# A change to a kernel

A Trainium2 kernel in Tile for eight cores. Each change is traced through the code before it is run; then its result is given, and at the end why.

## The inputs

From the reference program:

~~~python
D_MODEL = 1024
BATCH = 1
SEQ = 512
DEPTH = 1
CHUNK = 64
Q_BLOCK = 128
GLA_HEADS = 4
GLA_DK = 64
GLA_DV = 128
GLA_LOWRANK = 16
GLA_TAU = 16.0
FOX_HEADS = 8
FOX_HD = 64
D_FF = 2816
CONV_W = 3
EPS = 1e-6
GLA_WIDTH = GLA_HEADS * GLA_DV
FOX_WIDTH = FOX_HEADS * FOX_HD
IN_SPLITS = (GLA_HEADS * GLA_DK, GLA_HEADS * GLA_DK, GLA_WIDTH, GLA_WIDTH, GLA_LOWRANK,
             FOX_WIDTH, FOX_WIDTH, FOX_WIDTH, FOX_HEADS, D_MODEL, D_MODEL)
IN_COLS = sum(IN_SPLITS)
IN_OFFSETS = tuple(int(v) for v in np.cumsum(IN_SPLITS)[:-1])
kernel_name = 'hybrid_gla_fox_convffn_block'
_drawn_inputs = setup_float32
def setup_float32(seed: int = 0) -> dict:
    key = jax.random.key(0)
    ks = jax.random.split(key, 20)
    L = DEPTH
    nrm = jax.random.normal
    return {
        'x': nrm(ks[0], (BATCH, SEQ, D_MODEL), jnp.float32),
        'norm_mix_g': 1.0 + 0.02 * nrm(ks[1], (L, D_MODEL), jnp.float32),
        'w_in': nrm(ks[2], (L, D_MODEL, IN_COLS), jnp.float32) * D_MODEL ** -0.5,
        'gla_alpha_w2': nrm(ks[3], (L, GLA_LOWRANK, GLA_HEADS * GLA_DK), jnp.float32) * GLA_LOWRANK ** -0.5,
        'gla_alpha_b': 0.1 * nrm(ks[4], (L, GLA_HEADS * GLA_DK), jnp.float32),
        'gla_out_norm_g': 1.0 + 0.02 * nrm(ks[5], (L, GLA_WIDTH), jnp.float32),
        'fox_forget_b': 3.0 + nrm(ks[6], (L, FOX_HEADS), jnp.float32),
        'fox_q_norm_g': 1.0 + 0.02 * nrm(ks[7], (L, FOX_HD), jnp.float32),
        'fox_k_norm_g': 1.0 + 0.02 * nrm(ks[8], (L, FOX_HD), jnp.float32),
        'gate_b': 0.1 * nrm(ks[9], (L, 2, D_MODEL), jnp.float32),
        'w_gla_branch': nrm(ks[10], (L, GLA_WIDTH, D_MODEL), jnp.float32) * GLA_WIDTH ** -0.5,
        'w_fox_branch': nrm(ks[11], (L, FOX_WIDTH, D_MODEL), jnp.float32) * FOX_WIDTH ** -0.5,
        'w_out': nrm(ks[12], (L, D_MODEL, D_MODEL), jnp.float32) * D_MODEL ** -0.5,
        'norm_ffn_g': 1.0 + 0.02 * nrm(ks[13], (L, D_MODEL), jnp.float32),
        'w_up': nrm(ks[14], (L, D_MODEL, 2 * D_FF), jnp.float32) * D_MODEL ** -0.5,
        'conv_w': nrm(ks[15], (L, CONV_W, D_FF), jnp.float32) * CONV_W ** -0.5,
        'conv_b': 0.02 * nrm(ks[16], (L, D_FF), jnp.float32),
        'w_down': nrm(ks[17], (L, D_FF, D_MODEL), jnp.float32) * D_FF ** -0.5,
        'norm_final_g': 1.0 + 0.02 * nrm(ks[18], (D_MODEL,), jnp.float32),
    }
def setup_float32(seed=0):
    import zlib
    import numpy as np
    out = dict(_drawn_inputs(seed))
    spreads = {}
    factors = {'norm_mix_g': 3.38,
     'gla_alpha_b': 3.805,
     'gla_out_norm_g': 8.0,
     'fox_q_norm_g': 8.0,
     'fox_k_norm_g': 8.0,
     'gate_b': 3.737,
     'norm_ffn_g': 11.284,
     'conv_b': 16.702,
     'norm_final_g': 8.444}
    for name, (base, spread) in spreads.items():
        noise = np.random.default_rng([zlib.crc32(name.encode()), seed]).standard_normal(out[name].shape)
        drawn = base * np.exp(spread * noise) if base else spread * noise
        out[name] = __import__('jax').numpy.asarray(drawn.astype(out[name].dtype))
    for name, factor in factors.items():
        out[name] = (out[name] * factor).astype(out[name].dtype)
    return out
def setup_inputs():
    return {k: jnp.asarray(v).astype(jnp.bfloat16) for k, v in setup_float32(0).items()}
~~~

## The kernel

This version passes the check below.

~~~python
import numpy as np
from concourse import bass, mybir
from concourse.libnrt import CoreAddress, get_dma_mask_from_physical, logical_to_physical_core_id
from concourse.masks import make_identity
FP = mybir.dt.float32
BF = mybir.dt.bfloat16
U8 = mybir.dt.uint8
AF = mybir.ActivationFunctionType
ALU = mybir.AluOpType
ENG = mybir.EngineType
GROUPS = [list(range(8))]
ALL8 = ("core_a", "core_b", "hbm")
PAIRS = ("core_a", "core_b")
EPS = 1e-6
FT = (128, 128, 96)
def input_shard_spec():
    return {
        "x": (None, ALL8, None),
        "gla_alpha_w2": (None, None, PAIRS),
        "gla_alpha_b": (None, PAIRS),
        "gla_out_norm_g": (None, PAIRS),
        "fox_forget_b": (None, ALL8),
        "conv_w": (None, None, ALL8),
        "conv_b": (None, ALL8),
    }
def kernel(tc, ins, outs):
    nc = tc.nc
    out = outs[0]
    act = nc.scalar.activation
    vec = nc.vector
    pool = nc.gpsimd
    mm = nc.tensor.matmul
    ld = nc.sync.dma_start
    la = nc.scalar.dma_start
    with (
        tc.sbuf_pool(name="sb", bufs=1) as sb,
        tc.psum_pool(name="ps", bufs=8) as pp,
        tc.manual_schedule(engines={ENG.PE, ENG.SP, ENG.Pool, ENG.DVE, ENG.Activation}),
    ):
        def T(name, shape, dt=BF):
            return sb.tile(shape, dt, name=name)
        def F32(cols=512, parts=128):
            t = sb.tile([128, 512], FP, name="f32", tag="f32", bufs=11)
            return t[:parts, 0:cols]
        def PS(shape=(128, 512), dt=FP):
            return pp.tile(list(shape), dt, name="bank", tag="bank")
        evx = T("evx", [128, 2, 4, 8, 64])
        evgate = T("evgate", [128, 8, 2, 64])
        evg = T("evg", [128, 8, 64])
        evs = T("evs", [64, 8, 128])
        evf = T("evf", [128, 8, 64])
        evh = T("evh", [128, 4, 8, 2, 64])
        evhg = T("evhg", [128, 8, 512])
        evr = T("evr", [128, 8, 64], FP)
        evu = [T(f"evu{i}", [128, 8, 128]) for i in range(3)]
        fin = T("fin", [128, 8, 518], mybir.dt.uint16)
        outst = T("outst", [128, 4, 2, 512])
        wrm = T("wrm", [128, 512])
        vec.memset(wrm[:], 1.0)
        nc.scalar.preload_act_table_set("natural_log_exp_and_others")
        ident = T("ident", [128, 128])
        make_identity(nc, ident[:])
        xsl = T("xsl", [64, 1024])
        ld(out=xsl[:], in_=ins["x"][0])
        cg = T("cg", [8, 128])
        nc.scalar.dma_start(out=cg[:], in_=ins["norm_mix_g"].rearrange("o (k p) -> (o k) p", p=128))
        w2d = T("w2d", [17, 64])
        la(out=w2d[0:16, :], in_=ins["gla_alpha_w2"][0])
        la(out=w2d[16:17, :], in_=ins["gla_alpha_b"][0:1, :])
        pid = nc.sync.partition_id()
        hp = pid // 2
        wi = ins["w_in"][0].rearrange("(k p) c -> p k c", p=128)
        def wload(dst, off, n):
            return ld(out=dst, in_=wi[:, :, bass.ds(off, n)])
        col = lambda a: a.rearrange("o p -> p o")
        wglr = T("wglr", [128, 8, 16])
        wff = T("wff", [128, 8, 65])
        wgv = T("wgv", [128, 8, 128])
        wgqk = T("wgqk", [128, 8, 128])
        wfqk = T("wfqk", [128, 8, 128])
        wgr = T("wgr", [128, 8, 128])
        wgt = T("wgt", [128, 8, 256])
        c1 = T("c1", [128, 3])
        cgate = T("cgate", [128, 2])
        c2 = T("c2", [12, 128])
        c2a = T("c2a", [8, 128])
        pmask = T("pmask", [128, 3], FP)
        par = np.zeros((2, 128, 3), np.float32)
        par[0, 0:64, 0] = 1.0
        par[1, 64:128, 0] = 1.0
        par[0, :, 1] = 1.0
        par[1, :, 2] = 1.0
        ptab = nc.inline_tensor(par, name="parity")
        ld(out=wglr[:], in_=wi[:, :, 1536:1552])
        wload(wfqk[:, :, 0:64], pid * 64 + 1552, 64)
        wload(wfqk[:, :, 64:128], pid * 64 + 2064, 64)
        ld(out=c1[:, 0:1], in_=ins["fox_forget_b"][0:1, :].to_broadcast([128, 1]))
        ld(out=c1[0:64, 1:2], in_=col(ins["fox_q_norm_g"]))
        ld(out=c1[64:128, 1:2], in_=col(ins["fox_k_norm_g"]))
        ld(out=c1[:, 2:3], in_=col(ins["gla_out_norm_g"]))
        wfb = T("wfb", [128, 4, 1024])
        wgb = T("wgb", [128, 4, 1024])
        wo = T("wo", [128, 8, 1024])
        vec.memset(c2[:], 0.0)
        wu = T("wu", [128, 8, 2, 352])
        def load_rest(first):
            gated(wload(wff[:, :, 1:65], pid * 64 + 2576, 64), first)
            wload(wff[:, :, 0:1], pid + 3088, 1)
            wload(wgqk[:, :, 0:64], hp * 64, 64)
            wload(wgqk[:, :, 64:128], hp * 64 + 256, 64)
            wload(wgv[:], hp * 128 + 512, 128)
            ld(out=pmask[:], in_=ptab[bass.ds(pid % 2, 1), :, :].rearrange("o p f -> (o p) f"))
            wload(wgr[:], hp * 128 + 1024, 128)
            ld(out=cgate[:], in_=ins["gate_b"][0].rearrange("g c -> (g c)")[bass.ds(pid * 256, 256)].rearrange("(i p) -> p i", p=128))
            wload(wgt[:], pid * 256 + 3096, 256)
            ld(out=c2a[:], in_=ins["norm_ffn_g"].rearrange("o (k p) -> (o k) p", p=128))
            ld(out=wfb[:], in_=ins["w_fox_branch"][0].rearrange("(k p) c -> p k c", p=128))
            load_wgb(0)
            load_wgb(1)
        def load_wgb(h):
            return ld(out=wgb[:, 2 * h:2 * h + 2], in_=ins["w_gla_branch"][0].rearrange("(k p) c -> p k c", p=128)[:, 2 * h:2 * h + 2])
        def load_c2():
            for i in range(3):
                ld(out=c2[3 * i:3 + 3 * i, :FT[i]], in_=ins["conv_w"][0, :, i * 128:i * 128 + FT[i]])
                ld(out=c2[9 + i:10 + i, :FT[i]], in_=ins["conv_b"][:, i * 128:i * 128 + FT[i]])
        def load_wo(q):
            return ld(out=wo[:, 2 * q:2 * q + 2], in_=ins["w_out"][0].rearrange("(k p) c -> p k c", p=128)[:, 2 * q:2 * q + 2])
        def load_wu(j):
            wuv = ins["w_up"][0].rearrange("(k p) c -> p k c", p=128)
            return ld(out=wu[:, :, j, :], in_=wuv[:, :, bass.ds(pid * 352 + j * 2816, 352)])
        wd = T("wd", [128, 3, 8, 512])
        wdv = ins["w_down"][0].rearrange("(r f) c -> f r c", r=8)
        gz = T("gz", [128, 512])
        def load_gz():
            ld(out=gz[:], in_=ins["norm_final_g"].rearrange("(o c) -> o c", o=1)[:, bass.ds((pid % 2) * 512, 512)].to_broadcast([128, 512]))
        def gated(i, first):
            tc.add_manual_dep(i.ins, first.ins.name, mybir.DependencyInfo(mybir.DependencyClass.Sync, mybir.DependencyReason.DATA), reason="dma turn")
        def load_wd(i, first):
            gated(ld(out=wd[:FT[i], i], in_=wdv[i * 128:i * 128 + FT[i], :, bass.ds((pid % 2) * 512, 512)]), first)
        pc = T("pc", [128, 4], FP)
        vec.memset(pc[:, 0:1], EPS)
        vec.memset(pc[0:64, 1:2], 1.0)
        vec.memset(pc[64:128, 1:2], -1.0)
        vec.memset(pc[0:64, 2:3], float(np.log(0.125)))
        vec.memset(pc[64:128, 2:3], 0.0)
        epsc = pc[:, 0:1]
        ones = T("ones", [128, 128])
        vec.memset(ones[:], 1.0)
        blk2 = T("blk2", [128, 128])
        vec.memset(blk2[:], 0.0)
        vec.memset(blk2[0:64, 0:64], 1.0)
        vec.memset(blk2[64:128, 64:128], 1.0)
        zer = T("zer", [128, 128])
        vec.memset(zer[:], 0.0)
        scb = T("scb", [128, 2, 128])
        vec.memset(scb[:], 0.0)
        glrT = T("glrT", [17, 256])
        vec.memset(glrT[:], 1.0)
        gmf = T("gmf", [128, 128])
        pool.affine_select(gmf[:], blk2[:], [[1, 128]], ALU.is_ge, 0.0, base=0, channel_multiplier=-1)
        um = T("um", [128, 128])
        pool.affine_select(um[:], ones[:], [[1, 128]], ALU.is_ge, 0.0, base=0, channel_multiplier=-1)
        tri = T("tri", [128, 128])
        pool.affine_select(tri[:], zer[:], [[-1, 128]], ALU.is_ge, 1e30, base=0, channel_multiplier=1)
        ublk = T("ublk", [128, 128], FP)
        vec.tensor_scalar(ublk[:], gmf[:], -1.0 / 16, None, op0=ALU.mult)
        gm = T("gm", [128, 2, 128], U8)
        vec.tensor_copy(gm[:], gmf[:].unsqueeze(1).to_broadcast([128, 2, 128]))
        cgf = T("cgf", [128, 8], FP)
        c2f = T("c2f", [128, 12], FP)
        g2f = T("g2f", [128, 8], FP)
        s3 = lambda a: a.rearrange("p (s t) -> p s t", t=64)
        kb = lambda c: c.unsqueeze(2).to_broadcast([128, c.shape[1], 64])
        shared = [evx[:], evgate[:], evg[:], evs[:], evf[:], evh[:], evr[:], fin[:]] + [e[:] for e in evu]
        with (
            tc.collective(replica_groups=GROUPS, shared_outs=shared, sems=19) as cc,
        ):
            def bcast(i, dst, src, **kw):
                inc = cc.remote_dma_broadcast_einops(dst, src, remote_sem=cc.sems[i], **kw)
                cc.wait_inc(cc.sems[i], inc, acquire=[dst])
            def a2a(i, dst, src):
                bcast(i, dst, src, rearrange="R p S f -> S p R f")
            def ag(i, dst, src):
                bcast(i, dst, src, repeat="R p f -> S p R f")
            def warm(n, cols=512):
                p = PS()
                for _ in range(n):
                    mm(p[:, 0:cols], lhsT=wrm[:, 0:128], rhs=wrm[:, 0:cols], start=True, stop=True)
            warm(5)
            pcg = PS([128, 8], BF)
            nc.tensor.transpose(pcg[:], cg[:], ident[0:8, 0:8])
            warm(3)
            st = T("st", [64, 4], FP)
            junk = T("junk", [64, 2, 512])
            act(junk[:, 0], xsl[:, 0:512], AF.Square, accum_out=st[:, 0:1])
            vec.tensor_tensor_reduce(junk[:, 1], xsl[:, 512:1024], xsl[:, 512:1024], 1.0 / 1024, 0.0, ALU.mult, ALU.add, accum_out=st[:, 1:2])
            vec.tensor_scalar(st[:, 1:2], st[:, 1:2], 1.0, EPS, op0=ALU.mult, op1=ALU.add)
            act(st[:, 2:3], st[:, 0:1], AF.Ln, bias=st[:, 1:2], scale=1.0 / 1024)
            act(st[:, 3:4], st[:, 2:3], AF.Exp, scale=-0.5)
            dgx = T("dgx", [64, 2, 64])
            vec.tensor_scalar(dgx[:, 0], ident[0:64, 0:64], st[:, 3:4], None, op0=ALU.mult)
            vec.scalar_tensor_tensor(dgx[:, 1], ident[0:64, 0:64], st[:, 3:4], dgx[:, 0], op0=ALU.mult, op1=ALU.subtract)
            vec.tensor_copy(cgf[:], pcg[:])
            hs = T("hs", [128, 2, 4, 64])
            for h in range(2):
                pt = PS([128, 4, 64])
                for k in range(4):
                    for i in range(2):
                        mm(pt[:, k, :], lhsT=xsl[:, h * 512 + k * 128:h * 512 + (k + 1) * 128], rhs=dgx[:, i], start=(i == 0), stop=(i == 1))
                hs_op = vec.tensor_tensor(hs[:, h], pt[:], kb(cgf[:, 4 * h:4 * h + 4]), op=ALU.mult)
                for q in range(2):
                    bcast((0, 1, 17, 18)[2 * h + q], evx[:, h, 2 * q:2 * q + 2], hs[:, h, 2 * q:2 * q + 2], repeat="R p k t -> S p k R t")
            load_rest(hs_op)
            pdv = nc.vector.partition_id()
            half_dve = (pdv % 2) * 256
            res_dve = (pdv % 2) * 2048 + (pdv // 2) * 256
            pxs = PS([128, 8, 64], BF)
            for k in range(8):
                nc.tensor.transpose(pxs[:, k, :], xsl[:, k * 128:(k + 1) * 128], ident[0:64, 0:64])
            ppe = nc.tensor.partition_id()
            half_pe = (ppe % 2) * 256
            even_pe = (ppe // 2) * 256
            hk = lambda k: evx[:, k // 4, k % 4].rearrange("p r t -> p (r t)")
            hkt = lambda k, t: hk(k)[:, t * 128:(t + 1) * 128]
            warm(4)
            hx = lambda k: hk(k)[:, bass.ds(half_pe, 256)]
            hxt = lambda k, t: hk(k)[:, bass.ds(half_pe + t * 128, 128)]
            def part(p, w, c0, ks, half=False, n=128):
                for k in ks:
                    mm(p[:], lhsT=w[:, k, c0:c0 + n], rhs=hx(k) if half else hk(k), start=(k == 0), stop=(k == 7))
            def proj(w, c0=0, half=False):
                p = PS([128, 256 if half else 512])
                part(p, w, c0, range(8), half)
                return p
            pg = PS([16, 256])
            pfqk = PS()
            ptf = PS([128, 4, 65])
            def tmf(ks):
                for k in ks:
                    for t in range(4):
                        mm(ptf[:, t, :], lhsT=hkt(k, t), rhs=wff[:, k, :], start=(k == 0 and t == 0), stop=(k == 7), skip_group_check=True)
            for q in range(0, 8, 2):
                part(pg, wglr, 0, range(q, q + 2), True, 16)
                part(pfqk, wfqk, 0, range(q, q + 2))
            vec.tensor_copy(glrT[0:16, :], pg[:])
            pa = PS([128, 128])
            for t in range(2):
                mm(pa[:, t * 64:(t + 1) * 64], lhsT=glrT[:, t * 128:(t + 1) * 128], rhs=w2d[:], start=True, stop=True)
            ga = F32(128)
            gb = F32(128)
            fsq = T("fsq", [128, 512])
            act(fsq[:], pfqk[:], AF.Square)
            act(ga, pa[:], AF.Abs)
            vec.tensor_scalar(gb, pa[:], 0.0, None, op0=ALU.min)
            act(ga, ga, AF.Exp, scale=-1.0)
            act(ga, ga, AF.Ln, bias=1.0)
            c1f = T("c1f", [128, 3], FP)
            vec.tensor_copy(c1f[:], c1[:])
            vec.tensor_scalar(c1f[0:64, 1:2], c1f[0:64, 1:2], -0.125, None, op0=ALU.mult)
            fb, gqk, gout = c1f[:, 0:1], c1f[:, 1:2], c1f[:, 2:3]
            nla = T("nla", [128, 2, 2, 64], FP)
            dup = lambda a: a.rearrange("p (t d) -> p t d", d=64).unsqueeze(2).to_broadcast([128, 2, 2, 64])
            vec.tensor_tensor(nla[:], dup(ga), dup(gb), op=ALU.subtract)
            xs = T("xs", [128, 8, 64])
            vec.tensor_copy(xs[:], pxs[:])
            tmf(range(6))
            pss = PS()
            mm(pss[:], lhsT=blk2[:], rhs=fsq[:], start=True, stop=True)
            tmf(range(6, 8))
            ffc = T("ffc", [128, 4], FP)
            vec.tensor_scalar(ffc[:], ptf[:, :, 0], fb, None, op0=ALU.add)
            fr = F32()
            act(fr, pss[:], AF.Ln, bias=epsc, scale=1.0 / 64)
            act(fr, fr, AF.Exp, scale=-0.5)
            qT = T("qT", [64, 512])
            kT = T("kT", [64, 512])
            vec.scalar_tensor_tensor(kT[:], pfqk[64:128, :], gqk[64:128], fr[64:128, :], op0=ALU.mult, op1=ALU.mult)
            fl = T("fl", [128, 4, 4], FP)
            fh = T("fh", [128, 4])
            flo = T("flo", [128, 4])
            act(fl[:, 0, :], ffc[:], AF.Abs)
            act(fl[:, 1, :], fl[:, 0, :], AF.Exp, scale=-1.0)
            act(fl[:, 2, :], fl[:, 1, :], AF.Ln, bias=1.0)
            vec.scalar_tensor_tensor(fl[:, 3, :], ffc[:], 0.0, fl[:, 2, :], op0=ALU.min, op1=ALU.subtract)
            vec.tensor_copy(fh[:], fl[:, 3, :])
            vec.tensor_tensor(flo[:], fl[:, 3, :], fh[:], op=ALU.subtract)
            pcu = PS([128, 256])
            for t in range(2):
                mm(pcu[:, t * 128:(t + 1) * 128], lhsT=nla[:, t].rearrange("p e d -> p (e d)"), rhs=ublk[:],
                   start=True, stop=True)
            pgqk = proj(wgqk, half=True)
            ge = F32(256)
            act(ge, pcu[:], AF.Exp, scale=pc[:, 1:2], bias=pc[:, 2:3])
            gd = T("gd", [64, 4], FP)
            act(gd[:], pcu[0:64, :].rearrange("p (n l) -> p n l", l=64)[:, :, 63], AF.Exp)
            pcB = PS()
            pof = PS([128, 4])
            hl = (fh, flo)
            for j in range(4):
                for i, f in enumerate(hl):
                    mm(pcB[:, j * 128:(j + 1) * 128], lhsT=f[:, j:j + 1].to_broadcast([128, 128]), rhs=um[:], start=(i == 0), stop=(i == 1))
            n = 0
            for j in range(3):
                for f in hl:
                    mm(pof[:, j + 1:4], lhsT=ones[:], rhs=f[:, j:j + 1].to_broadcast([128, 3 - j]), start=(n == 0), stop=(n == 5), skip_group_check=True)
                    n += 1
            off = T("off", [128, 4], FP)
            vec.tensor_copy(off[:, 1:4], pof[:, 1:4])
            vec.scalar_tensor_tensor(qT[:], pfqk[0:64, :], gqk[0:64], fr[0:64, :], op0=ALU.mult, op1=ALU.mult)
            cB = F32()
            act(cB[:, 0:128], pcB[:, 0:128], AF.Copy)
            for j in range(1, 4):
                act(cB[:, j * 128:(j + 1) * 128], pcB[:, j * 128:(j + 1) * 128], AF.Identity, bias=off[:, j:j + 1])
            qe = T("qe", [64, 256])
            ke = T("ke", [64, 256])
            vec.tensor_tensor(ke[:], pgqk[64:128, :], ge[64:128, :], op=ALU.mult)
            vec.tensor_tensor(qe[:], pgqk[0:64, :], ge[0:64, :], op=ALU.mult)
            gP = T("gP", [64, 4], FP)
            qd = T("qd", [64, 3, 64])
            qP = T("qP", [64, 4, 64])
            q3 = qe[:].rearrange("p (n l) -> p n l", l=64)
            ptg = PS([128, 2, 128])
            for k in range(8):
                for t in range(2):
                    mm(ptg[:, t, :], lhsT=hxt(k, t), rhs=wgv[:, k, :], start=(k == 0 and t == 0), stop=(k == 7), skip_group_check=True)
            tmg = T("tmg", [128, 2, 128])
            fv = T("fv", [128, 4, 64])
            vd = T("vd", [128, 4, 2, 64])
            act(fv[:], ptf[:, :, 1:65], AF.Copy)
            act(tmg[:], ptg[:], AF.Copy)
            gbf = T("gbf", [128, 2], FP)
            sendgt = T("sendgt", [128, 8, 2, 64])
            gate_op = [None]
            def gate_1(i, p):
                e = F32()
                act(e, p[:], AF.Exp, scale=-1.0, bias=gbf[:, i:i + 1])
                return e
            def gate_2(e):
                act(e, e, AF.Ln, bias=1.0)
            def gate_3(i, e):
                gate_op[0] = act(sendgt[:, :, i, :], s3(e), AF.Exp, scale=-1.0)
            lg = [F32((t + 1) * 128) for t in range(4)]
            pm = [T(f"pm{t}", [128, (t + 1) * 128]) for t in range(4)]
            pT = [T(f"pT{t}", [128, t + 1, 128]) for t in range(4)]
            dg = [T(f"dg{t}", [128, 128]) for t in range(4)]
            fs = [T(f"fs{t}", [128, 4], FP) for t in range(4)]
            sp = [None] * 4
            def qk(t):
                w = (t + 1) * 128
                sp[t] = PS([128, w])
                mm(sp[t][:], lhsT=qT[:, t * 128:w], rhs=kT[:, 0:w], start=True, stop=False, skip_group_check=True)
                mm(sp[t][:, t * 128:w], lhsT=ident[:], rhs=tri[:], start=False, stop=True, skip_group_check=True)
            def logit(t):
                w = (t + 1) * 128
                vec.tensor_tensor_reduce(lg[t], sp[t][:], cB[:, 0:w], 1.0, 3e38, ALU.add, ALU.min, accum_out=fs[t][:, 0:1])
            def expo(t):
                act(pm[t][:], lg[t], AF.Exp, scale=-1.0, bias=fs[t][:, 0:1], accum_out=fs[t][:, 2:3])
            def diag(t, e=vec):
                vec.reciprocal(fs[t][:, 3:4], fs[t][:, 2:3])
                e.tensor_scalar(dg[t][:], ident[:], fs[t][:, 3:4], None, op0=ALU.mult)
            def ptrans(t, cp=None):
                q = PS([128, t + 1, 128])
                for j in range(t + 1):
                    mm(q[:, j, :], lhsT=pm[t][:, j * 128:(j + 1) * 128], rhs=dg[t][:], start=True, stop=True)
                if cp is None:
                    act(pT[t][:], q[:], AF.Copy)
                else:
                    vec.tensor_copy(pT[t][:], q[:])
            def pv(t):
                w = (t + 1) * 128
                for j in range(t + 1):
                    mm(poT[:, t * 128:w], lhsT=vd[:, j].rearrange("p a d -> p (a d)"), rhs=pT[t][:, j, :], start=(j == 0), stop=(j == t), skip_group_check=True)
            gv = lambda t, lo=0, hi=128: tmg[lo:hi, t, :]
            pool.tensor_copy(vd[:], fv[:].unsqueeze(2).to_broadcast([128, 4, 2, 64]))
            pool.tensor_copy(gP[:, 0:1], pmask[0:64, 2:3])
            for n in range(3):
                pool.tensor_tensor(gP[:, n + 1:n + 2], gP[:, n:n + 1], gd[:, n:n + 1], op=ALU.mult)
            sendg = T("sendg", [128, 2, 256])
            pool.memset(sendg[:], 0.0)
            pool.tensor_tensor(qP[:], q3, gP[:].unsqueeze(2).to_broadcast([64, 4, 64]), op=ALU.mult)
            pool.tensor_tensor(qd[:], q3[:, 1:4], gd[:, 0:3].unsqueeze(2).to_broadcast([64, 3, 64]), op=ALU.mult)
            qk(3)
            logit(3)
            expo(3)
            pkd = PS([128, 2, 64], BF)
            for t in range(2):
                nc.tensor.transpose(pkd[:, t, :], ke[:, t * 128:(t + 1) * 128], ident[0:64, 0:64])
            ket = T("ket", [128, 2, 64])
            vec.tensor_copy(ket[:], pkd[:])
            qk(2)
            logit(2)
            expo(2)
            qk(1)
            pkv = [PS([64, 2, 128]), PS([64, 2, 128])]
            for n in range(4):
                b = (n % 2) * 64
                mm(pkv[n % 2][:, n // 2, :], lhsT=ket[b:b + 64, n // 2, :], rhs=gv(n // 2, b, b + 64), start=True, stop=True)
            qk(0)
            psc = PS([128, 2, 128])
            for t in range(2):
                mm(psc[:, t, :], lhsT=ke[:, t * 128:(t + 1) * 128], rhs=qe[:, t * 128:(t + 1) * 128], start=True, stop=True)
            R = F32(512, 64).rearrange("p (n d) -> p n d", n=4)
            Rb = T("Rb", [64, 3, 128])
            sfin = T("sfin", [64, 128])
            vec.tensor_copy(R[:, 0, :], pkv[0][:, 0, :])
            logit(1)
            expo(1)
            pgr = proj(wgr, half=True)
            diag(3)
            ptrans(3)
            logit(0)
            expo(0)
            def rstep(n):
                vec.scalar_tensor_tensor(R[:, n + 1, :], R[:, n, :], gd[:, n:n + 1], pkv[(n + 1) % 2][:, (n + 1) // 2, :], op0=ALU.mult, op1=ALU.add)
            rstep(0)
            pgt0 = PS()
            part(pgt0, wgt, 0, range(2))
            diag(2)
            ptrans(2)
            rstep(1)
            rstep(2)
            sfin_op = vec.tensor_scalar(sfin[:], R[:, 3, :], gd[:, 3:4], None, op0=ALU.mult)
            ag(10, evs[:], sfin[:])
            gated(load_wo(0), sfin_op)
            diag(1)
            part(pgt0, wgt, 0, range(2, 4))
            poT = PS()
            pv(3)
            sl = F32(256)
            act(sl, pgr[:], AF.Exp, scale=-1.0)
            act(sl, sl, AF.Ln, bias=1.0)
            ptrans(1, vec)
            part(pgt0, wgt, 0, range(4, 5))
            diag(0)
            pool.tensor_copy(Rb[:], R[:, 0:3, :])
            ptrans(0, vec)
            vec.copy_predicated(scb[:], gm[:], psc[:])
            part(pgt0, wgt, 0, range(5, 6))
            pv(2)
            pv(1)
            pv(0)
            sendf = T("sendf", [128, 512])
            sendf_op = vec.tensor_scalar(sendf[:], poT[:], pmask[:, 0:1], None, op0=ALU.mult)
            a2a(2, evf[:], s3(sendf[:]))
            gated(load_wo(1), sendf_op)
            part(pgt0, wgt, 0, range(6, 8))
            vec.tensor_scalar(gbf[:], cgate[:], -1.0, None, op0=ALU.mult)
            pog = PS([128, 256])
            for t in range(2):
                mm(pog[:, t * 128:(t + 1) * 128], lhsT=gv(t), rhs=scb[:, t, :], start=(t == 0), stop=False, skip_group_check=True)
            for n in range(1, 4):
                mm(pog[:, n * 64:(n + 1) * 64], lhsT=Rb[:, n - 1, :], rhs=qd[:, n - 1, :], start=False, stop=False, skip_group_check=True)
            act(sl, sl, AF.Exp, scale=-1.0)
            vec.scalar_tensor_tensor(sl, pgr[:], gout, sl, op0=ALU.mult, op1=ALU.mult)
            mm(pog[:], lhsT=evs[:].rearrange("p r d -> p (r d)")[:, bass.ds(even_pe, 128)], rhs=qP[:].rearrange("p n l -> p (n l)"),
               start=False, stop=True, skip_group_check=True)
            ge0 = gate_1(0, pgt0)
            gsq = T("gsq", [128, 256])
            act(gsq[:], pog[:], AF.Square)
            vec.tensor_tensor(sl, pog[:], sl, op=ALU.mult)
            pgt1 = PS()
            part(pgt1, wgt, 128, range(1))
            pgs = PS([128, 256])
            mm(pgs[:], lhsT=ones[:], rhs=gsq[:], start=True, stop=True)
            part(pgt1, wgt, 128, range(1, 8))
            grs = F32(256)
            gate_2(ge0)
            act(grs, pgs[:], AF.Ln, bias=epsc, scale=1.0 / 128)
            act(grs, grs, AF.Exp, scale=-0.5)
            sendg_op = vec.tensor_tensor(sendg[:].rearrange("p a t -> p (a t)")[:, bass.ds(half_dve, 256)], sl, grs, op=ALU.mult)
            a2a(4, evg[:], sendg[:].rearrange("p a (s t) -> p (a s) t", t=64))
            gated(load_wo(2), sendg_op)
            gate_3(0, ge0)
            ge1 = gate_1(1, pgt1)
            gate_2(ge1)
            gate_3(1, ge1)
            a2a(3, evgate[:].rearrange("p r i t -> p r (i t)"), sendgt[:].rearrange("p s i t -> p s (i t)"))
            gated(load_wo(3), gate_op[0])
            load_wu(0)
            load_c2()
            load_gz()
            sgl = evgate[:, 0:4].rearrange("p r i t -> p (r i) t")
            sfx = evgate[:, 4:8].rearrange("p r i t -> p (r i) t")
            of = T("of", [128, 4, 64])
            vec.tensor_tensor(of[:], evf[:, 0::2, :], evf[:, 1::2, :], op=ALU.add)
            og = T("og", [128, 4, 64])
            og_op = vec.tensor_tensor(og[:], evg[:, 0::2, :], evg[:, 1::2, :], op=ALU.add)
            pg2 = PS([128, 8], BF)
            nc.tensor.transpose(pg2[:], c2a[:], ident[0:8, 0:8])
            vec.tensor_copy(g2f[:], pg2[:])
            psf = PS([128, 8, 64])
            for m in range(8):
                for j in range(4):
                    mm(psf[:, m, :], lhsT=wfb[:, j, m * 128:(m + 1) * 128], rhs=of[:, j, :], start=(j == 0), stop=(j == 3))
            y = T("y", [128, 8, 64])
            v3 = lambda a: a.rearrange("p (k t) -> p k t", t=64)
            yf = v3(F32())
            yg = v3(F32())
            warm(3)
            psg = [PS([128, 4, 64]), PS([128, 4, 64])]
            for h in range(2):
                for m in range(4):
                    for j in range(4):
                        mm(psg[h][:, m, :], lhsT=wgb[:, j, (4 * h + m) * 128:(4 * h + m + 1) * 128], rhs=og[:, j, :], start=(j == 0), stop=(j == 3))
            for h in range(2):
                hs_ = slice(4 * h, 4 * h + 4)
                vec.tensor_tensor(yf[:, hs_], psf[:, hs_], sfx[:, hs_], op=ALU.mult)
                vec.tensor_tensor(yg[:, hs_], psg[h][:], sgl[:, hs_], op=ALU.mult)
                (vec if h else pool).tensor_tensor(y[:, hs_], yf[:, hs_], yg[:, hs_], op=ALU.add)
            warm(4)
            px = [PS([128, 4, 64]), PS([128, 4, 64])]
            order = [(k, m) for k in range(4) for m in range(8)] + [(k, m) for h in range(2) for k in range(4, 8) for m in range(4 * h, 4 * h + 4)]
            for k, m in order:
                mm(px[m // 4][:, m % 4, :], lhsT=wo[:, k, m * 128:(m + 1) * 128], rhs=y[:, k, :],
                   start=(k == 0 and m % 4 == 0), stop=(k == 7), skip_group_check=True)
            xq = T("xq", [128, 8, 64])
            xb = T("xb", [128, 8, 64])
            pxq = PS([128, 64])
            for h in range(2):
                hs_ = slice(4 * h, 4 * h + 4)
                xb_op = vec.tensor_tensor(xb[:, hs_], px[h][:], xs[:, hs_], op=ALU.add)
                for q in (2 * h, 2 * h + 1):
                    ag((5, 9, 11, 16)[q], evh[:, q].rearrange("p r k t -> p r (k t)"), xb[:, 2 * q:2 * q + 2].rearrange("p k t -> p (k t)"))
                act(xq[:, hs_], xb[:, hs_], AF.Square)
                for k in range(4 * h, 4 * h + 4):
                    mm(pxq[:], lhsT=ones[:], rhs=xq[:, k, :], start=(k == 0), stop=(k == 7))
            xr = T("xr", [128, 64], FP)
            act(xr[:], pxq[:], AF.Ln, bias=epsc, scale=1.0 / 1024)
            last_exp = act(xr[:], xr[:], AF.Exp, scale=-0.5)
            ag(12, evr[:], xr[:])
            gated(load_wu(1), last_exp)
            load_wd(0, last_exp)
            load_wd(1, last_exp)
            rall = evr[:].rearrange("p r t -> p (r t)")
            nc.scalar.preload_act_table_set("gelu_apprx_tanh_and_others")
            warm(3)
            for k in range(8):
                vec.tensor_scalar(evhg[:, k].rearrange("p (r t) -> p r t", t=64), evh[:, k // 2, :, k % 2, :], g2f[:, k:k + 1], None, op0=ALU.mult)
            pu = {}
            def up(i, j, ks=range(8)):
                F = FT[i]
                if ks[0] == 0:
                    pu[i, j] = PS([F, 512])
                p = pu[i, j]
                for k in ks:
                    mm(p[:], lhsT=wu[:, k, j, i * 128:i * 128 + F], rhs=evhg[:, k], start=(k == 0), stop=(k == 7))
                return p[:]
            cs = [F32(512, F) for F in FT]
            ars = [F32(512, F) for F in FT]
            w = lambda i, j: c2f[:FT[i], 3 * i + j:1 + 3 * i + j]
            def scale(i, a):
                F = FT[i]
                vec.tensor_tensor(ars[i], a, rall[:F], op=ALU.mult)
                act(cs[i], ars[i], AF.Identity, scale=w(i, 2), bias=c2f[:F, 9 + i:10 + i])
            def conv(i):
                c, ar = cs[i], ars[i]
                vec.scalar_tensor_tensor(c[:, 1:], ar[:, 0:511], w(i, 1), c[:, 1:], op0=ALU.mult, op1=ALU.add)
                vec.scalar_tensor_tensor(c[:, 2:], ar[:, 0:510], w(i, 0), c[:, 2:], op0=ALU.mult, op1=ALU.add)
                act(c, c, AF.Gelu_apprx_tanh)
                pool.tensor_tensor(c, c, rall[:FT[i]], op=ALU.mult)
            def emit(i, v):
                F = FT[i]
                u = T(f"u{i}", [F, 4, 2, 128])
                q = lambda a: a.rearrange("p (a t) -> p a t", a=4)
                op = vec.tensor_tensor(u[:, :, 0, :], q(cs[i]), q(v), op=ALU.mult)
                vec.tensor_copy(u[:, :, 1, :], u[:, :, 0, :])
                a2a(6 + i, evu[i][:F], u[:].rearrange("p a b t -> p (a b) t"))
                if i == 0:
                    load_wd(2, op)
            for ks in (range(2), range(2, 4)):
                for i in range(2):
                    up(i, 0, ks)
            a0 = up(0, 0, range(4, 8))
            a1 = up(1, 0, range(4, 8))
            pc2 = PS([128, 12], BF)
            nc.tensor.transpose(pc2[:], c2[:], ident[0:12, 0:12])
            vec.tensor_copy(c2f[:], pc2[:])
            a2 = up(2, 0)
            scale(0, a0)
            conv(0)
            scale(1, a1)
            resT = T("resT", [128, 4, 2, 64])
            for q in range(2):
                vec.tensor_copy(resT[:, 2 * q:2 * q + 2].rearrange("p k a t -> p a k t"),
                                evh[:].rearrange("p q r k t -> p (q r k t)")[:, bass.ds(res_dve + q * 1024, 256)].rearrange("p (a k t) -> p a k t", a=2, k=2))
            v0 = up(0, 1)
            v1 = up(1, 1)
            conv(1)
            scale(2, a2)
            emit(0, v0)
            conv(2)
            emit(1, v1)
            emit(2, up(2, 1))
            nc.scalar.preload_act_table_set("natural_log_exp_and_others")
            SL = (slice(0, 256), slice(256, 384), slice(384, 512))
            pd = [PS([128, 256]), PS([128, 128]), PS([128, 128])]
            def down(i, c):
                F = FT[i]
                for r in range(8):
                    mm(pd[c][:], lhsT=evu[i][:F, r, :], rhs=wd[:F, i, r, SL[c]], start=(i == 0 and r == 0), stop=(i == 2 and r == 7), skip_group_check=True)
            for i in range(3):
                for c in range(3):
                    down(i, c)
                if i == 0:
                    for k in range(4):
                        c = max(0, k - 1)
                        o = (k % 2) * 128 if c == 0 else 0
                        mm(pd[c][:, o:o + 128], lhsT=resT[:, k].rearrange("p a t -> p (a t)"), rhs=ident[:],
                           start=False, stop=False, skip_group_check=True)
            zj = T("zj", [128, 512])
            zr = T("zr", [128, 8], FP)
            fz = lambda r, c: fin[:, r, c].bitcast(BF)
            def zsq(c):
                act(zj[:, SL[c]], pd[c][:], AF.Square, accum_out=fin[:, 0, 512 + 2 * c:514 + 2 * c].bitcast(FP))
            def zout(c):
                vec.tensor_tensor(fz(0, SL[c]), pd[c][:], gz[:, SL[c]], op=ALU.mult)
            zout(0)
            zsq(0)
            zout(1)
            zsq(1)
            zsq(2)
            zout(2)
            view = out[0].rearrange("(g p) f -> g p f", p=128)
            phys = lambda arm, r: logical_to_physical_core_id(arm.logical - arm.logical % 8 + r, arm.node_id_4)
            turns = ((1,), (2, 3), (4, 5, 6, 7))
            for arm in tc.SwitchCoreId([ENG.Pool, ENG.SP, ENG.Activation, ENG.DVE], n=128):
                rank = arm.logical % 8
                if rank:
                    dst = CoreAddress.from_physical(phys(arm, 0))
                    for part_ in (slice(0, 256), slice(256, 518)):
                        cc.remote_dma(fin[:, rank, part_], fin[:, 0, part_], remote_sem=cc.sems[13 + min(rank // 2, 2)], pid=dst.pnc, routing_id=dst.rid,
                                      dma_engine_mask=get_dma_mask_from_physical(arm.pa.phys, phys(arm, 0)))
                else:
                    for b, ranks in enumerate(turns):
                        inc = sum(2 * bin(get_dma_mask_from_physical(phys(arm, r), arm.pa.phys)).count("1") for r in ranks)
                        cc.wait_inc(cc.sems[13 + b], inc, acquire=[fin[:, r, :] for r in ranks])
                        gs = ((0,), (1,), (2, 3))[b]
                        n = len(gs)
                        bs = slice(gs[0], gs[0] + n)
                        vec.tensor_reduce(zr[:, bs], fin[:, 2 * gs[0]:2 * gs[0] + 2 * n, 512:518].bitcast(FP).rearrange("p (g r) c -> p g r c", g=n), axis=mybir.AxisListType.XY, op=ALU.add)
                        act(zr[:, bs], zr[:, bs], AF.Ln, bias=epsc, scale=1.0 / 1024)
                        act(zr[:, 4 + gs[0]:4 + gs[0] + n], zr[:, bs], AF.Exp, scale=-0.5)
                        for g in gs:
                            vec.tensor_scalar(outst[:, g], fz(slice(2 * g, 2 * g + 2), slice(0, 512)), zr[:, 4 + g:5 + g], None, op0=ALU.mult)
                            ld(out=view[g], in_=outst[:, g].rearrange("p h f -> p (h f)"))
~~~

## The check

Each version is built for the chip and then run in the instruction-level simulator with its race detector on. The run must end, and the outputs must be finite and agree with the reference within bounds. A version can fail by a data race, a semaphore race, a deadlock, NaN or inf, wrong values, a read of memory that it has not written, or a refusal by the build. The simulator fills memory that was never written with NaN and refuses most reads of bytes that still belong to an earlier tile. Tile gives a tile its slot at its first write; tiles of one tag take their slots in the order in which the code first writes them, while other ready work may be reordered; a deadlock over slots is found when the kernel is built. The race detector takes semaphore waits and drains, with what follows from them, as order. Queue order serves between TensorE's matmuls and transposes, except in the row-tile case below; on another engine it does not order a compute instruction's write after an earlier compute instruction's read, whatever the distance. It also counts as data races, when nothing orders them, two engines on one PSUM bank and 32-partition quadrant, reads included; two matmuls from different row tiles of one tiling mode into one bank and quadrant; and two Pool instructions in which different Q7 cores both read or both write the same 16 partitions, the cores being counted from each operand's start partition. A wait on an engine's compute instruction covers its earlier compute instructions. Most reads of SBUF or PSUM bytes last written under another tensor's name are refused, padding included.

## Change 1, to the kernel above

~~~diff
--- before.py
+++ after.py
@@ -116,7 +116,6 @@
             ld(out=c2a[:], in_=ins["norm_ffn_g"].rearrange("o (k p) -> (o k) p", p=128))
             ld(out=wfb[:], in_=ins["w_fox_branch"][0].rearrange("(k p) c -> p k c", p=128))
             load_wgb(0)
-            load_wgb(1)
         def load_wgb(h):
             return ld(out=wgb[:, 2 * h:2 * h + 2], in_=ins["w_gla_branch"][0].rearrange("(k p) c -> p k c", p=128)[:, 2 * h:2 * h + 2])
         def load_c2():
@@ -232,6 +231,10 @@
                 p = PS([128, 256 if half else 512])
                 part(p, w, c0, range(8), half)
                 return p
+            c1f = T("c1f", [128, 3], FP)
+            vec.tensor_copy(c1f[:], c1[:])
+            vec.tensor_scalar(c1f[0:64, 1:2], c1f[0:64, 1:2], -0.125, None, op0=ALU.mult)
+            fb, gqk, gout = c1f[:, 0:1], c1f[:, 1:2], c1f[:, 2:3]
             pg = PS([16, 256])
             pfqk = PS()
             ptf = PS([128, 4, 65])
@@ -254,41 +257,38 @@
             vec.tensor_scalar(gb, pa[:], 0.0, None, op0=ALU.min)
             act(ga, ga, AF.Exp, scale=-1.0)
             act(ga, ga, AF.Ln, bias=1.0)
-            c1f = T("c1f", [128, 3], FP)
-            vec.tensor_copy(c1f[:], c1[:])
-            vec.tensor_scalar(c1f[0:64, 1:2], c1f[0:64, 1:2], -0.125, None, op0=ALU.mult)
-            fb, gqk, gout = c1f[:, 0:1], c1f[:, 1:2], c1f[:, 2:3]
             nla = T("nla", [128, 2, 2, 64], FP)
             dup = lambda a: a.rearrange("p (t d) -> p t d", d=64).unsqueeze(2).to_broadcast([128, 2, 2, 64])
-            vec.tensor_tensor(nla[:], dup(ga), dup(gb), op=ALU.subtract)
-            xs = T("xs", [128, 8, 64])
-            vec.tensor_copy(xs[:], pxs[:])
             tmf(range(6))
             pss = PS()
             mm(pss[:], lhsT=blk2[:], rhs=fsq[:], start=True, stop=True)
             tmf(range(6, 8))
             ffc = T("ffc", [128, 4], FP)
+            vec.tensor_tensor(nla[:], dup(ga), dup(gb), op=ALU.subtract)
             vec.tensor_scalar(ffc[:], ptf[:, :, 0], fb, None, op0=ALU.add)
+            xs = T("xs", [128, 8, 64])
+            vec.tensor_copy(xs[:], pxs[:])
+            gbf = T("gbf", [128, 2], FP)
             fr = F32()
             act(fr, pss[:], AF.Ln, bias=epsc, scale=1.0 / 64)
-            act(fr, fr, AF.Exp, scale=-0.5)
-            qT = T("qT", [64, 512])
-            kT = T("kT", [64, 512])
-            vec.scalar_tensor_tensor(kT[:], pfqk[64:128, :], gqk[64:128], fr[64:128, :], op0=ALU.mult, op1=ALU.mult)
             fl = T("fl", [128, 4, 4], FP)
             fh = T("fh", [128, 4])
             flo = T("flo", [128, 4])
             act(fl[:, 0, :], ffc[:], AF.Abs)
             act(fl[:, 1, :], fl[:, 0, :], AF.Exp, scale=-1.0)
             act(fl[:, 2, :], fl[:, 1, :], AF.Ln, bias=1.0)
+            act(fr, fr, AF.Exp, scale=-0.5)
             vec.scalar_tensor_tensor(fl[:, 3, :], ffc[:], 0.0, fl[:, 2, :], op0=ALU.min, op1=ALU.subtract)
             vec.tensor_copy(fh[:], fl[:, 3, :])
             vec.tensor_tensor(flo[:], fl[:, 3, :], fh[:], op=ALU.subtract)
+            qT = T("qT", [64, 512])
+            kT = T("kT", [64, 512])
+            vec.scalar_tensor_tensor(kT[:], pfqk[64:128, :], gqk[64:128], fr[64:128, :], op0=ALU.mult, op1=ALU.mult)
+            pgqk = proj(wgqk, half=True)
             pcu = PS([128, 256])
             for t in range(2):
                 mm(pcu[:, t * 128:(t + 1) * 128], lhsT=nla[:, t].rearrange("p e d -> p (e d)"), rhs=ublk[:],
                    start=True, stop=True)
-            pgqk = proj(wgqk, half=True)
             ge = F32(256)
             act(ge, pcu[:], AF.Exp, scale=pc[:, 1:2], bias=pc[:, 2:3])
             gd = T("gd", [64, 4], FP)
@@ -305,8 +305,8 @@
                     mm(pof[:, j + 1:4], lhsT=ones[:], rhs=f[:, j:j + 1].to_broadcast([128, 3 - j]), start=(n == 0), stop=(n == 5), skip_group_check=True)
                     n += 1
             off = T("off", [128, 4], FP)
+            vec.scalar_tensor_tensor(qT[:], pfqk[0:64, :], gqk[0:64], fr[0:64, :], op0=ALU.mult, op1=ALU.mult)
             vec.tensor_copy(off[:, 1:4], pof[:, 1:4])
-            vec.scalar_tensor_tensor(qT[:], pfqk[0:64, :], gqk[0:64], fr[0:64, :], op0=ALU.mult, op1=ALU.mult)
             cB = F32()
             act(cB[:, 0:128], pcB[:, 0:128], AF.Copy)
             for j in range(1, 4):
@@ -314,21 +314,20 @@
             qe = T("qe", [64, 256])
             ke = T("ke", [64, 256])
             vec.tensor_tensor(ke[:], pgqk[64:128, :], ge[64:128, :], op=ALU.mult)
-            vec.tensor_tensor(qe[:], pgqk[0:64, :], ge[0:64, :], op=ALU.mult)
             gP = T("gP", [64, 4], FP)
             qd = T("qd", [64, 3, 64])
             qP = T("qP", [64, 4, 64])
             q3 = qe[:].rearrange("p (n l) -> p n l", l=64)
             ptg = PS([128, 2, 128])
-            for k in range(8):
-                for t in range(2):
-                    mm(ptg[:, t, :], lhsT=hxt(k, t), rhs=wgv[:, k, :], start=(k == 0 and t == 0), stop=(k == 7), skip_group_check=True)
+            def gval(ks):
+                for k in ks:
+                    for t in range(2):
+                        mm(ptg[:, t, :], lhsT=hxt(k, t), rhs=wgv[:, k, :], start=(k == 0 and t == 0), stop=(k == 7), skip_group_check=True)
+            gval(range(4))
             tmg = T("tmg", [128, 2, 128])
             fv = T("fv", [128, 4, 64])
             vd = T("vd", [128, 4, 2, 64])
             act(fv[:], ptf[:, :, 1:65], AF.Copy)
-            act(tmg[:], ptg[:], AF.Copy)
-            gbf = T("gbf", [128, 2], FP)
             sendgt = T("sendgt", [128, 8, 2, 64])
             gate_op = [None]
             def gate_1(i, p):
@@ -377,37 +376,42 @@
                 pool.tensor_tensor(gP[:, n + 1:n + 2], gP[:, n:n + 1], gd[:, n:n + 1], op=ALU.mult)
             sendg = T("sendg", [128, 2, 256])
             pool.memset(sendg[:], 0.0)
-            pool.tensor_tensor(qP[:], q3, gP[:].unsqueeze(2).to_broadcast([64, 4, 64]), op=ALU.mult)
-            pool.tensor_tensor(qd[:], q3[:, 1:4], gd[:, 0:3].unsqueeze(2).to_broadcast([64, 3, 64]), op=ALU.mult)
             qk(3)
             logit(3)
             expo(3)
+            qk(2)
+            gval(range(4, 8))
+            act(tmg[:], ptg[:], AF.Copy)
+            vec.tensor_tensor(qe[:], pgqk[0:64, :], ge[0:64, :], op=ALU.mult)
+            pool.tensor_tensor(qP[:], q3, gP[:].unsqueeze(2).to_broadcast([64, 4, 64]), op=ALU.mult)
+            pool.tensor_tensor(qd[:], q3[:, 1:4], gd[:, 0:3].unsqueeze(2).to_broadcast([64, 3, 64]), op=ALU.mult)
             pkd = PS([128, 2, 64], BF)
             for t in range(2):
                 nc.tensor.transpose(pkd[:, t, :], ke[:, t * 128:(t + 1) * 128], ident[0:64, 0:64])
+            logit(2)
+            expo(2)
             ket = T("ket", [128, 2, 64])
             vec.tensor_copy(ket[:], pkd[:])
-            qk(2)
-            logit(2)
-            expo(2)
             qk(1)
+            logit(1)
+            expo(1)
+            qk(0)
             pkv = [PS([64, 2, 128]), PS([64, 2, 128])]
             for n in range(4):
                 b = (n % 2) * 64
                 mm(pkv[n % 2][:, n // 2, :], lhsT=ket[b:b + 64, n // 2, :], rhs=gv(n // 2, b, b + 64), start=True, stop=True)
-            qk(0)
             psc = PS([128, 2, 128])
             for t in range(2):
                 mm(psc[:, t, :], lhsT=ke[:, t * 128:(t + 1) * 128], rhs=qe[:, t * 128:(t + 1) * 128], start=True, stop=True)
             R = F32(512, 64).rearrange("p (n d) -> p n d", n=4)
             Rb = T("Rb", [64, 3, 128])
             sfin = T("sfin", [64, 128])
+            diag(3)
             vec.tensor_copy(R[:, 0, :], pkv[0][:, 0, :])
-            logit(1)
-            expo(1)
-            pgr = proj(wgr, half=True)
-            diag(3)
+            pgr = PS([128, 256])
+            part(pgr, wgr, 0, range(2), True)
             ptrans(3)
+            part(pgr, wgr, 0, range(2, 8), True)
             logit(0)
             expo(0)
             def rstep(n):
@@ -419,10 +423,13 @@
             ptrans(2)
             rstep(1)
             rstep(2)
+            vec.tensor_scalar(gbf[:], cgate[:], -1.0, None, op0=ALU.mult)
             sfin_op = vec.tensor_scalar(sfin[:], R[:, 3, :], gd[:, 3:4], None, op0=ALU.mult)
             ag(10, evs[:], sfin[:])
-            gated(load_wo(0), sfin_op)
+            gated(load_wgb(1), sfin_op)
+            load_wo(0)
             diag(1)
+            diag(0)
             part(pgt0, wgt, 0, range(2, 4))
             poT = PS()
             pv(3)
@@ -431,7 +438,6 @@
             act(sl, sl, AF.Ln, bias=1.0)
             ptrans(1, vec)
             part(pgt0, wgt, 0, range(4, 5))
-            diag(0)
             pool.tensor_copy(Rb[:], R[:, 0:3, :])
             ptrans(0, vec)
             vec.copy_predicated(scb[:], gm[:], psc[:])
@@ -444,7 +450,6 @@
             a2a(2, evf[:], s3(sendf[:]))
             gated(load_wo(1), sendf_op)
             part(pgt0, wgt, 0, range(6, 8))
-            vec.tensor_scalar(gbf[:], cgate[:], -1.0, None, op0=ALU.mult)
             pog = PS([128, 256])
             for t in range(2):
                 mm(pog[:, t * 128:(t + 1) * 128], lhsT=gv(t), rhs=scb[:, t, :], start=(t == 0), stop=False, skip_group_check=True)
@@ -459,10 +464,10 @@
             act(gsq[:], pog[:], AF.Square)
             vec.tensor_tensor(sl, pog[:], sl, op=ALU.mult)
             pgt1 = PS()
-            part(pgt1, wgt, 128, range(1))
+            part(pgt1, wgt, 128, range(4))
             pgs = PS([128, 256])
             mm(pgs[:], lhsT=ones[:], rhs=gsq[:], start=True, stop=True)
-            part(pgt1, wgt, 128, range(1, 8))
+            part(pgt1, wgt, 128, range(4, 8))
             grs = F32(256)
             gate_2(ge0)
             act(grs, pgs[:], AF.Ln, bias=epsc, scale=1.0 / 128)
@@ -470,8 +475,8 @@
             sendg_op = vec.tensor_tensor(sendg[:].rearrange("p a t -> p (a t)")[:, bass.ds(half_dve, 256)], sl, grs, op=ALU.mult)
             a2a(4, evg[:], sendg[:].rearrange("p a (s t) -> p (a s) t", t=64))
             gated(load_wo(2), sendg_op)
+            ge1 = gate_1(1, pgt1)
             gate_3(0, ge0)
-            ge1 = gate_1(1, pgt1)
             gate_2(ge1)
             gate_3(1, ge1)
             a2a(3, evgate[:].rearrange("p r i t -> p r (i t)"), sendgt[:].rearrange("p s i t -> p s (i t)"))
@@ -506,7 +511,7 @@
                 hs_ = slice(4 * h, 4 * h + 4)
                 vec.tensor_tensor(yf[:, hs_], psf[:, hs_], sfx[:, hs_], op=ALU.mult)
                 vec.tensor_tensor(yg[:, hs_], psg[h][:], sgl[:, hs_], op=ALU.mult)
-                (vec if h else pool).tensor_tensor(y[:, hs_], yf[:, hs_], yg[:, hs_], op=ALU.add)
+                vec.tensor_tensor(y[:, hs_], yf[:, hs_], yg[:, hs_], op=ALU.add)
             warm(4)
             px = [PS([128, 4, 64]), PS([128, 4, 64])]
             order = [(k, m) for k in range(4) for m in range(8)] + [(k, m) for h in range(2) for k in range(4, 8) for m in range(4 * h, 4 * h + 4)]
@@ -533,7 +538,10 @@
             load_wd(1, last_exp)
             rall = evr[:].rearrange("p r t -> p (r t)")
             nc.scalar.preload_act_table_set("gelu_apprx_tanh_and_others")
-            warm(3)
+            pc2 = PS([128, 12], BF)
+            nc.tensor.transpose(pc2[:], c2[:], ident[0:12, 0:12])
+            vec.tensor_copy(c2f[:], pc2[:])
+            warm(2)
             for k in range(8):
                 vec.tensor_scalar(evhg[:, k].rearrange("p (r t) -> p r t", t=64), evh[:, k // 2, :, k % 2, :], g2f[:, k:k + 1], None, op0=ALU.mult)
             pu = {}
@@ -572,21 +580,18 @@
                     up(i, 0, ks)
             a0 = up(0, 0, range(4, 8))
             a1 = up(1, 0, range(4, 8))
-            pc2 = PS([128, 12], BF)
-            nc.tensor.transpose(pc2[:], c2[:], ident[0:12, 0:12])
-            vec.tensor_copy(c2f[:], pc2[:])
             a2 = up(2, 0)
             scale(0, a0)
+            scale(1, a1)
             conv(0)
-            scale(1, a1)
+            v0 = up(0, 1)
+            v1 = up(1, 1)
+            conv(1)
+            scale(2, a2)
             resT = T("resT", [128, 4, 2, 64])
             for q in range(2):
                 vec.tensor_copy(resT[:, 2 * q:2 * q + 2].rearrange("p k a t -> p a k t"),
                                 evh[:].rearrange("p q r k t -> p (q r k t)")[:, bass.ds(res_dve + q * 1024, 256)].rearrange("p (a k t) -> p a k t", a=2, k=2))
-            v0 = up(0, 1)
-            v1 = up(1, 1)
-            conv(1)
-            scale(2, a2)
             emit(0, v0)
             conv(2)
             emit(1, v1)
~~~

### Trace

1. Hunks in diff order.
- `load_wgb(1)` leaves `load_rest`.
- `c1f` and its views move ahead of the `pg`/`pfqk` matmuls.
- `nla`, `xs`, `fr` Exp and `kT` move later; `gbf` is allocated earlier; `pgqk` is written before `pcu`.
- `qT` swaps with `off`.
- `qe` leaves the place after `ke`; the `ptg` group is split through `gval`; `tmg` moves.
- `qk(2)`, `qe`, `qP`, `qd`, `pkd`, `logit`/`expo`, `qk(0)` and `diag(3)` are reordered; `pgr` is split around `ptrans(3)`.
- `gbf` is written before `sfin`; `load_wgb(1)` is gated on `sfin_op`, with `load_wo(0)` ungated behind it; `diag(0)` moves up.
- `pgt1` is split 4/4 around `pgs`; `gate_1(1)` precedes `gate_3(0)`.
- `y` half 0 moves from Pool to Vector.
- `pc2`/`c2f` move ahead of `warm(2)`; `scale(1)` precedes `conv(0)`; `v0`, `v1`, `conv(1)`, `scale(2)` precede `resT`.

2. Loads. Does any reader of `wgb` lose its data? `load_wgb(1)` writes `wgb[:, 2:4]`, and the only reader is the `psg` loop, later in code, so Tile orders it. `load_wgb` returns the `ld` result, so `gated(load_wgb(1), sfin_op)` gets an instruction with `.ins`. `load_wo(0)` writes `wo[:, 0:2]`, which nothing accessed earlier; losing its manual dependency leaves no hazard, only timing. `sfin_op` depends on nothing loaded behind it on SP: `wgv`, `wgr`, `wgt`, `wfb` are all issued in `load_rest`. No cycle.

3. `c1f` early. All of `c1` is loaded: column 0 on 128 partitions, column 1 as 0:64 and 64:128, column 2 on 128. Those loads are on SP before `load_rest`, which waits for `hs_op`. On Vector the copy now follows `hs_op`; the loads do not need it. Readers `ffc`, `kT`, `qT` and `sl` come later, under the same name. Closed.

4. `gbf`. The tile is named earlier but written by `vec.tensor_scalar(gbf[:], cgate[:], ...)` before `sfin`; its reads in `gate_1` come afterwards in code. `cgate` comes from `load_rest`. Closed.

5. PSUM slots, eight banks, first-write order after `pxs`: warm, `pg`, `pfqk`, `pa`, `ptf`, `pss`, `pgqk`, `pcu`, `pcB`, `pof`, `ptg`, `sp3`, `sp2`, `pkd`, `sp1`, `sp0`, `pkv0`, `pkv1`, `psc`, `pgr`, q3, `pgt0`, q2. Could a late `xs` keep a bank that the Tensor queue needs? At `pgqk` the open ones are at most `pxs`, `pfqk`, `pa`, `ptf`, `pss`, `pgqk`: six. `pcu` needs `nla`, which follows both readers of `pa`, so with `pcu`, `pcB`, `pof` it is at most eight. `pss` goes by `fr` Ln, and `pxs` by `xs`, which waits on `ffc`, hence on `ptf`, already issued. Both happen without a later matmul.

6. Next, the `ptg`/`sp` stretch. `pgqk` is held until `qe`, now after `logit(3)`. On Vector the order is `ke`, `logit(3)`, `qe`, `logit(2)`, `ket`, `logit(1)`, `diag(3)`, `R`. `logit(3)` needs `sp3` and `cB`; `cB` needs `off`, which needs `pof`, issued earlier. At `sp2` the irreducible holder is `ptg`, plus `sp2`. `ptg` ends with `tmg` after `gval(range(4, 8))`, which needs no new bank. `pkd` needs `ke`; `pkv` needs `ket` and `tmg`; `psc` needs `qe`. Each producer waits on matmuls already issued.

7. Peak afterwards: `sp0`, `pkv0`, `pkv1`, `psc`, `pgr`, q3, `pgt0` make seven, and q2 the eighth. `sp0` goes by `logit(0)`, behind `diag(3)` and the `R` copy, both served by earlier matmuls; q3 goes by the ScalarE copy behind `expo(1)`. `poT` then takes a bank freed by q3, q2 or `sp0`, and `rstep(2)` frees `pkv`. No slot cycle appears.

8. Is the split `ptg` group safe? `start` is true only at k=0, t=0 in the first call; k=4..7 add with `start=False`. The Trainium skill's PSUM page says first_mm clears bits in its own bank only; the intervening `qk(3)` and `qk(2)` starts lie in other live banks. t=1 at k=0 finds clear bits and overwrites. `pgr` split 0..1 and 2..7, and `pgt1` split 0..3 and 4..7, behave alike, with q3 and `pgs` in other banks. `gate_1(1, pgt1)` reads after k=7.

9. Row tiles: `pkv[0]` takes lhsT from partition 0 and `pkv[1]` from 64, into separate banks. A bank taken over from `sp` or `pkd` is released by its Vector reader, which follows that matmul's completion; so differing row tiles in a reused bank are ordered.

10. Pool queue: `vd`, `gP`, `sendg` memset, `qP`, `qd`, `Rb` keep their relative order, so core pairings are unaltered. `qP` and `qd` read `q3`, a view of `qe` made before the write; the instructions themselves are traced after the `qe` write. The `y` half that left Pool removes a cross-engine hop; the operands `yf`, `yg`, `y` are 128-partition SBUF, legal on Vector.

11. The `f32` tag, 11 slots: `ga`, `gb`, `fr`, `ge`, `cB`, `lg3`, `lg2`, `lg1`, `R`, `lg0`, `sl` is eleven. `ge0`, `grs` and `ge1` take those of `ga`, `gb`, `fr` and others, whose last readers `nla` and `qT` lie far back. At the end `ars0`, `cs0`, `ars1`, `cs1`, `ars2`, `cs2` are six, with the rest released.

12. ScalarE order: `fr` Ln, three `fl` ops, `fr` Exp; the Exp still precedes `kT` and `qT`. Vector `fl[:, 3]` waits on ScalarE, which waits on `ffc`, earlier on Vector. `diag(0)` needs `expo(0)`, ahead of the `ptrans(2)` copy on ScalarE, so it does not wait on `ptrans(1, vec)` behind it.

13. Tail. `pc2` needs `load_c2`, issued on SP before `load_wu(1)` waits for `last_exp`; both precede the transpose without needing it. The copy fills `c2f` before any `scale`. Banks `a0`, `a1`, `a2`, `v0`, `v1`, `v2` are six. On Vector: `ars0`, `ars1`, `conv(0)`, `conv(1)`, `ars2`, `resT`, `emit(0)`; each `cs` is complete before its conv, and the Pool multiply follows Gelu. `resT` still precedes the `down` matmuls. The collectives 10, 2, 4, 3 and 6..8 keep order and semaphores.

14. The riskiest new access is the longer hold on `pgqk` by the late `qe`, with `ptg` open across `qk(3)` and `qk(2)`; `act(tmg[:], ptg[:], AF.Copy)` and the `qe` line, both served by matmuls already issued, close it. No fault was found, so the forecast is a pass.

Verdict before the run: it passes the check (chance of passing: 90 in 100).

### Result

The version passed the check.

## Why change 1 passed

A near version read memory that it had not written, or went out of bounds:

~~~text
concourse.bass_interp.WorkerFailure: Worker process crashed during simulation: 1 (exit code 1), 2 (exit code 1), 3 (exit code 1), 4 (exit code 1), 5 (exit code 1), 6 (exit code 1), 7 (exit code 1), 8 (exit code 1)
Worker 1 raised RuntimeError: Attempt to read data for sbuf tensor qe_406 (id: 78) accessed memory that's uninitialized
(The other workers' errors are in this exception's `raised`, and on stderr.)
~~~

From that version to this one:

~~~diff
--- before.py
+++ after.py
@@ -377,6 +377,4 @@
             sendg = T("sendg", [128, 2, 256])
             pool.memset(sendg[:], 0.0)
-            pool.tensor_tensor(qP[:], q3, gP[:].unsqueeze(2).to_broadcast([64, 4, 64]), op=ALU.mult)
-            pool.tensor_tensor(qd[:], q3[:, 1:4], gd[:, 0:3].unsqueeze(2).to_broadcast([64, 3, 64]), op=ALU.mult)
             qk(3)
             logit(3)
@@ -386,4 +384,6 @@
             act(tmg[:], ptg[:], AF.Copy)
             vec.tensor_tensor(qe[:], pgqk[0:64, :], ge[0:64, :], op=ALU.mult)
+            pool.tensor_tensor(qP[:], q3, gP[:].unsqueeze(2).to_broadcast([64, 4, 64]), op=ALU.mult)
+            pool.tensor_tensor(qd[:], q3[:, 1:4], gd[:, 0:3].unsqueeze(2).to_broadcast([64, 3, 64]), op=ALU.mult)
             pkd = PS([128, 2, 64], BF)
             for t in range(2):
~~~

The riskiest move is the write of `qe`. Change 1 takes `vec.tensor_tensor(qe[:], pgqk[0:64, :], ge[0:64, :], op=ALU.mult)` from just after `ke` and puts it behind `logit(3)`, `expo(3)`, `qk(2)` and `gval(range(4, 8))`. `q3 = qe[:].rearrange(...)` stays early, but it is only a view and reads nothing.

The actual early readers are the two Pool instructions, `pool.tensor_tensor(qP[:], q3, ...)` and `pool.tensor_tensor(qd[:], q3[:, 1:4], ...)`. Here both stand directly after the `qe` write, so Tile records a read after a write and makes Pool wait for Vector. `psc`, the remaining reader of `qe`, comes later still.

The near version left both Pool lines after `pool.memset(sendg[:], 0.0)`, ahead of the write. With no earlier writer in code order there was nothing to wait for, and its run stopped with `sbuf tensor qe_406 ... accessed memory that's uninitialized`. The message names the tensor, not the reader; `qP`, the first in Pool's order, is likely the one. Moving those two lines is the whole difference between the versions.

The deciding rule, that Tile draws dependencies in the order the code writes accesses, is how Tile traces instructions; the near version's message and the pass after the two lines moved agree with it.

On a chip. No chip run of this version is shown, and a pass in the simulator leaves that open.

The trace in hindsight. The forecast was right. Step 10 decided it: `q3` is a view taken before the write, while "the instructions themselves are traced after the `qe` write". Step 14 ranks the late `qe` as a bank-holding risk; the near run shows the sharper risk was its readers' place in code, which step 10 had already closed. Recounted: eleven `f32` tiles through `sl`, at most eight banks at `pof`, and `ptg` open across `qk(3)` and `qk(2)`. The pass settles the bank, slot and row-tile doubts of steps 5 to 9 and 11 for this build and simulator. It does not show which banks were reused. No step rested on left-out lines.

To carry over. When a change moves a tile's write later in Tile code, list every instruction that reads it, also through a view named earlier, and check that each stands after the write; a reader left ahead of it gets no wait.
